# A change to a kernel

A Trainium2 kernel in Tile for eight cores. Each change is traced through the code before it is run; then its result is given, and at the end why.

## The inputs

From the reference program:

~~~python
D_MODEL = 1024
BATCH = 1
SEQ = 256
DEPTH = 1
DEC_BATCH = 1
DEC_SEQ = 1024
PAST_LEN = 256
GRID_W = 64
MIX_WIDTH = D_MODEL
CONV_WIDTH = MIX_WIDTH // 2
SSD_WIDTH = MIX_WIDTH - CONV_WIDTH
SSD_HEAD_DIM = 64
SSD_HEADS = SSD_WIDTH // SSD_HEAD_DIM
SSD_GROUPS = 2
HEADS_PER_GROUP = SSD_HEADS // SSD_GROUPS
D_STATE = 128
CHUNK = 128
KSIZE = 3
D_FF = 2816
N_MOD = 6
EPS = 1e-6
SSD_CONV_CH = SSD_WIDTH + 2 * SSD_GROUPS * D_STATE
D_IN_PROJ = 3 * CONV_WIDTH + 2 * SSD_WIDTH + 2 * SSD_GROUPS * D_STATE + 2 * SSD_HEADS
kernel_name = "hybrid_shortconv_ssd_convffn_diffusion_step"
_drawn_inputs = setup_float32
def setup_float32(seed: int = 0) -> dict:
    key = jax.random.key(0)
    ks = jax.random.split(key, 32)
    f32 = jnp.float32
    nrm = lambda k, shp, s: jax.random.normal(k, shp, f32) * s
    dt0 = jnp.exp(jax.random.uniform(ks[14], (DEPTH, 2, SSD_HEADS), f32, np.log(1e-3), np.log(1e-1)))
    return {
        "x_prompt": nrm(ks[0], (BATCH, SEQ, D_MODEL), 1.0),
        "x_sample": nrm(ks[1], (DEC_BATCH, DEC_SEQ, D_MODEL), 1.0),
        "state_ssd_fwd": nrm(ks[2], (DEC_BATCH, DEPTH, SSD_HEADS, SSD_HEAD_DIM, D_STATE), 0.5),
        "state_ssd_bwd": nrm(ks[3], (DEC_BATCH, DEPTH, SSD_HEADS, SSD_HEAD_DIM, D_STATE), 0.5),
        "c": nrm(ks[4], (DEC_BATCH, D_MODEL), 1.0),
        "c_ctx": nrm(ks[5], (D_MODEL,), 1.0),
        "g_norm1": 1.0 + nrm(ks[6], (DEPTH, D_MODEL), 0.02),
        "g_norm2": 1.0 + nrm(ks[7], (DEPTH, D_MODEL), 0.02),
        "w_ada": nrm(ks[8], (DEPTH, D_MODEL, N_MOD * D_MODEL), 0.5 * D_MODEL ** -0.5),
        "b_ada": nrm(ks[9], (DEPTH, N_MOD * D_MODEL), 0.02),
        "w_in": nrm(ks[10], (DEPTH, D_MODEL, D_IN_PROJ), D_MODEL ** -0.5),
        "w_conv_short": nrm(ks[11], (DEPTH, KSIZE, CONV_WIDTH), KSIZE ** -0.5),
        "w_conv_ssd": nrm(ks[12], (DEPTH, KSIZE, SSD_CONV_CH), KSIZE ** -0.5),
        "b_conv_ssd": nrm(ks[13], (DEPTH, SSD_CONV_CH), 0.02),
        "dt_bias": jnp.log(jnp.expm1(dt0)),
        "a_log": jnp.log(jax.random.uniform(ks[15], (DEPTH, 2, SSD_HEADS), f32, 1.0, 16.0)),
        "d_skip": 1.0 + nrm(ks[16], (DEPTH, SSD_HEADS), 0.1),
        "g_ssd_norm": 1.0 + nrm(ks[17], (DEPTH, SSD_WIDTH), 0.02),
        "w_out": nrm(ks[18], (DEPTH, MIX_WIDTH, D_MODEL), MIX_WIDTH ** -0.5),
        "w_up": nrm(ks[19], (DEPTH, D_MODEL, 2 * D_FF), D_MODEL ** -0.5),
        "w_ffn_conv": nrm(ks[20], (DEPTH, KSIZE, KSIZE, 2 * D_FF), KSIZE ** -1.0),
        "b_ffn_conv": nrm(ks[21], (DEPTH, 2 * D_FF), 0.02),
        "w_down": nrm(ks[22], (DEPTH, D_FF, D_MODEL), D_FF ** -0.5),
        "g_final": 1.0 + nrm(ks[23], (D_MODEL,), 0.02),
    }
def setup_float32(seed=0):
    import zlib
    import numpy as np
    out = dict(_drawn_inputs(seed))
    spreads = {}
    factors = {'g_norm2': 8.0, 'd_skip': 3.871, 'g_ssd_norm': 8.0, 'b_ffn_conv': 8.0, 'g_final': 2.9}
    for name, (base, spread) in spreads.items():
        noise = np.random.default_rng([zlib.crc32(name.encode()), seed]).standard_normal(out[name].shape)
        drawn = base * np.exp(spread * noise) if base else spread * noise
        out[name] = __import__('jax').numpy.asarray(drawn.astype(out[name].dtype))
    for name, factor in factors.items():
        out[name] = (out[name] * factor).astype(out[name].dtype)
    return out
def setup_inputs():
    return {k: jnp.asarray(v).astype(jnp.bfloat16) for k, v in setup_float32(0).items()}
~~~

## The kernel

This version passes the check below. Parts that the changes do not touch are left out, as marked.

~~~python
from contextlib import ExitStack
from concourse import mybir
import concourse.bass as bass
from concourse.masks import make_identity
from concourse.libnrt import PhysicalAddress
from concourse.replica_groups import get_dma_mask_from_physical, logical_to_physical_core_id
bf = mybir.dt.bfloat16
f32 = mybir.dt.float32
AF = mybir.ActivationFunctionType
OP = mybir.AluOpType
AX = mybir.AxisListType
ALL = ("core_a", "core_b", "hbm")
G = [list(range(8))]
# ... lines 14 to 28 left out
def kernel(tc, ins, outs):
    nc = tc.nc
    V, A, P, T, SP = nc.vector, nc.scalar, nc.gpsimd, nc.tensor, nc.sync
    pid = nc.partition_id()
    grp = pid // 4
    def dep(later, earlier):
        tc.add_manual_dep(later.ins, earlier.ins.name,
                          mybir.DependencyInfo(mybir.DependencyClass.Sync, mybir.DependencyReason.DATA), reason="")
    def bcast(dst, src, stream=None, **kw):
        with tc.collective(replica_groups=G, shared_outs=[dst], sems=1, stream=stream) as cc:
            (s,) = cc.sems
            inc = cc.remote_dma_broadcast_einops(dst, src, remote_sem=s, **kw)
            cc.wait_inc(s, inc, acquire=[dst])
    ET = mybir.EngineType
    with tc.manual_schedule(engines={ET.PE, ET.DVE, ET.Activation, ET.SP, ET.Pool}), \
            tc.sbuf_pool(name="sb", bufs=1) as pool, \
            tc.tile_pool(name="ps", bufs=8, space=bass.MemoryType.PSUM) as psp:
# ... lines 46 to 48 left out
        def sb(shape, dt, name):
            return pool.tile(shape, dt, name=name)
        def sc_(shape, dt, name):
            return pool2.tile(shape, dt, name=name)
        cnt = [0]
        def ps(shape, dt=f32):
            cnt[0] += 1
            return psp.tile(shape, dt, name=f"p{cnt[0]}", tag="ps")
        cl = sb([128, 2], bf, "cl")
        xs_t = sb([128, 1024], bf, "xs_t")
        xp_t = sc_([32, 1024], bf, "xp_t")
        A.dma_start(out=xp_t[:], in_=ins["x_prompt"][0])
        A.dma_start(out=xs_t[:], in_=ins["x_sample"][0])
        rowh = sb([16, 128], bf, "rowh")
        P.memset(rowh[:], 0.0)
        SP.dma_start(out=cl[:, 0:1], in_=ins["c"][0].unsqueeze(1))
        SP.dma_start(out=cl[:, 1:2], in_=ins["c_ctx"][:].unsqueeze(1))
        wada0 = sc_([128, 2048], bf, "wada0")
        SP.dma_start(out=wada0[:], in_=ins["w_ada"][0][:, 0:2048])
        rowg = sb([72, 128], bf, "rowg")
        SP.dma_start(out=rowg[0:48], in_=ins["b_ada"][0].rearrange("(t p) -> t p", p=128))
        SP.dma_start(out=rowg[48:56], in_=ins["g_norm1"][0].rearrange("(t p) -> t p", p=128))
# ... lines 71 to 77 left out
        SP.dma_start(out=wi[:, :, 384:400], in_=wiv[:, :, 3072:3088])
        SP.dma_start(out=rowg[56:64], in_=ins["g_norm2"][0].rearrange("(t p) -> t p", p=128))
        SP.dma_start(out=rowg[64:72], in_=ins["g_final"][:].rearrange("(t p) -> t p", p=128))
# ... lines 81 to 84 left out
        idn = sb([128, 128], bf, "idn")
# ... lines 86 to 89 left out
        SP.dma_start(out=rowh[0:3, 0:64].rearrange("t (w q) -> t w q", w=4), in_=bcv[:, :, bass.ds(pid, 1), :].rearrange("t w u q -> t w (u q)"))
        SP.dma_start(out=rowh[0:3, 64:128], in_=ins["w_conv_ssd"][0][:, bass.ds(pid * 64, 64)])
        bbv = ins["b_conv_ssd"][:, 512:1024].rearrange("t (w r q) -> t w r q", w=4, r=8)
        SP.dma_start(out=rowh[3:4, 0:64].rearrange("t (w q) -> t w q", w=4), in_=bbv[:, :, bass.ds(pid, 1), :].rearrange("t w u q -> t w (u q)"))
        SP.dma_start(out=rowh[3:4, 64:128], in_=ins["b_conv_ssd"][:, bass.ds(pid * 64, 64)])
        SP.dma_start(out=rowh[4:7, 64:128], in_=ins["w_conv_short"][0])
        SP.dma_start(out=rowh[7:15, 64:128], in_=ins["g_ssd_norm"][0].rearrange("(r q) -> r q", r=8))
        small = sb([128, 5], bf, "small")
        SP.dma_start(out=small[:, 0:2], in_=ins["dt_bias"][0].rearrange("a b -> (a b)").partition_broadcast(128))
        SP.dma_start(out=small[:, 2:4], in_=ins["a_log"][0].rearrange("a b -> (a b)").partition_broadcast(128))
        SP.dma_start(out=small[:, 4:5], in_=ins["d_skip"][0].partition_broadcast(128))
        st_t = sb([64, 2, 128], bf, "st_t")
        SP.dma_start(out=st_t[:, 0, :], in_=ins["state_ssd_fwd"][0, 0, 0])
        SP.dma_start(out=st_t[:, 1, :], in_=ins["state_ssd_bwd"][0, 0, 0])
# ... lines 104 to 109 left out
        junkS = sb([128, 1024], bf, "junkS")
        tS = sb([128, 1024], bf, "tS")
        sc = sb([128, 2], bf, "sc")
        A.activation(out=sc[:], in_=cl[:], func=AF.Silu)
        A.activation(out=junkS[:], in_=xs_t[:], func=AF.Square, accum_out=ss1[:, 0:1])
        V.scalar_tensor_tensor(out=tS[0:32], in0=xp_t[:], scalar=1.0, in1=xp_t[:], op0=OP.mult, op1=OP.mult, accum_out=ss1[0:32, 1:2])
        ms1 = sb([128, 2], f32, "ms1")
        rs1 = [sb([128, 1], f32, f"rs1{i}") for i in range(2)]
        V.tensor_scalar(out=ms1[0:32, 1:2], in0=ss1[0:32, 1:2], scalar1=1.0 / 1024, scalar2=EPS, op0=OP.mult, op1=OP.add)
        P.tensor_tensor(out=rs1[1][0:32], in0=ms1[0:32, 1:2], in1=mhalf[0:32], op=OP.pow)
        V.tensor_scalar(out=ms1[:, 0:1], in0=ss1[:, 0:1], scalar1=1.0 / 1024, scalar2=EPS, op0=OP.mult, op1=OP.add)
        P.tensor_tensor(out=rs1[0][:], in0=ms1[:, 0:1], in1=mhalf[:], op=OP.pow)
        xn_s = sc_([128, 1024], bf, "xn_s")
        xn_p = sc_([32, 1024], bf, "xn_p")
        V.tensor_scalar(out=xn_p[:], in0=xp_t[:], scalar1=rs1[1][0:32], scalar2=None, op0=OP.mult)
        V.tensor_scalar(out=xn_s[:], in0=xs_t[:], scalar1=rs1[0][:], scalar2=None, op0=OP.mult)
        hPr = sb([128, 8, 256], bf, "hPr")
        hSr = [sb([128, 8, 512], bf, f"hSr{i}") for i in range(2)]
# ... lines 128 to 131 left out
        g1, g2, gf = gall[:, 48:56], gall[:, 56:64], gall[:, 64:72]
        modall = sb([128, 48, 2], f32, "modall")
# ... lines 134 to 141 left out
        def ada_sum(part, t0, t1):
            n = t1 - t0
            V.tensor_reduce(out=modall[:, t0:t1, :].rearrange("p t c -> p (t c)"), in_=adag[part][:].rearrange("p r f -> p f r"), axis=AX.X, op=OP.add)
            V.tensor_tensor(out=modall[:, t0:t1, :], in0=modall[:, t0:t1, :], in1=bada[:, t0:t1].unsqueeze(2).to_broadcast([128, n, 2]), op=OP.add)
        with tc.collective(replica_groups=G, shared_outs=[hPr[:], adag[0][:], hSr[0][:], hSr[1][:]], sems=4, stream="c1") as cc:
            ada_mm(0, 0, 16, wada0)
            i1 = cc.remote_dma_broadcast_einops(adag[0][:], adap[0][:], remote_sem=cc.sems[1], repeat="R p f -> S p R f")
            pt = ps([128, 8, 32], bf)
# ... lines 150 to 152 left out
            i0 = cc.remote_dma_broadcast_einops(hPr[:], hoP[:].rearrange("p k t -> p (k t)"), remote_sem=cc.sems[0], repeat="R p f -> S p R f")
            pt = ps([128, 8, 128], bf)
# ... lines 155 to 158 left out
            i2 = cc.remote_dma_broadcast_einops(hSr[0][:], hoS[:, 0].rearrange("p k t -> p (k t)"), remote_sem=cc.sems[2], repeat="R p f -> S p R f")
            i3 = cc.remote_dma_broadcast_einops(hSr[1][:], hoS[:, 1].rearrange("p k t -> p (k t)"), remote_sem=cc.sems[3], repeat="R p f -> S p R f")
            idf = sb([16, 16], f32, "idf")
            make_identity(nc, idf[:])
            ones = sb([128, 128], bf, "ones")
            P.memset(ones[:], 1.0)
            tri = sb([128, 2, 128], bf, "tri")
            neg = sb([128, 2, 2, 128], bf, "neg")
# ... lines 167 to 173 left out
            rowb = sb([24, 128], bf, "rowb")
# ... lines 175 to 187 left out
            cc.wait_inc(cc.sems[0], i0, acquire=[hPr[:]])
            cc.wait_inc(cc.sems[1], i1, acquire=[adag[0][:]])
            cc.wait_inc(cc.sems[2], i2, acquire=[hSr[0][:]])
            cc.wait_inc(cc.sems[3], i3, acquire=[hSr[1][:]])
# ... lines 192 to 196 left out
        V.scalar_tensor_tensor(out=s1[:], in0=modall[:, 8:16, :], scalar=1.0, in1=g1.unsqueeze(2).to_broadcast([128, 8, 2]), op0=OP.add, op1=OP.mult)
# ... lines 198 to 213 left out
        for i, off in enumerate((0, 1536, 512, 1024)):
            d_ = load_wi(i + 1, off)
# ... lines 216 to 220 left out
        hall = sb([128, 16], f32, "hall")
# ... lines 222 to 224 left out
        dgd = sb([128, 64], bf, "dgd")
        def ffn_small_loads():
            for i in range(2):
                for dj in range(3):
                    for di in range(3):
                        SP.dma_start(out=roww[i * 33 + di * 11:i * 33 + di * 11 + 11, dj * 32:dj * 32 + 32],
                                     in_=ins["w_ffn_conv"][0][di, dj:dj + 1, bass.ds(pid * 352 + i * 2816, 352)].rearrange("u (t c) -> (u t) c", c=32))
# ... lines 232 to 247 left out
        wo = sc_([128, 8, 1024], bf, "wo")
        wu = sb([128, 8, 704], bf, "wu")
        hcb = sc_([128, 1280], bf, "hcb")
        zs = sc_([128, 1280], bf, "zs")
        gbb = sc_([64, 1280], bf, "gbb")
        def seg(t, i, lo=0, hi=128, off=0):
            return t[lo:hi, off:off + 1024].rearrange("p (r h t) -> p r h t", r=8, h=2)[:, :, i - 1, :]
        def proj(ct, i):
            pp = ps([128, 256 if i == 0 else 512])
            for k in range(8):
                rhs = hsc[:, k, 1024:1280] if i == 0 else hscv[:, k, :, i - 1, :]
                T.matmul(out=pp[:], lhsT=wi[:, k, ct * 128:(ct + 1) * 128], rhs=rhs, start=(k == 0), stop=(k == 7))
            return pp if i == 0 else pp[:].rearrange("p (r t) -> p r t", r=8)
# ... lines 261 to 274 left out
        csegs = [(preP, gcP, 0, 1024, 256), (preS, gcS, 0, 0, 512), (preS, gcS, 512, 512, 512)]
        bcseg = [(1024, 1280), (0, 1024)]
        qs = sb([128, 10, 2], f32, "qs")
        dah = sb([128, 2, 10, 2], bf, "dah")
        with tc.collective(replica_groups=G, shared_outs=[dtag[:], bcA[:], adag[1][:]], sems=4, stream="c2") as cc:
# ... lines 280 to 294 left out
            j0 = cc.remote_dma_broadcast_einops(dtag[:], dto[:], remote_sem=cc.sems[0], repeat="R p f -> S p R f")
            cc.wait_inc(cc.sems[0], j0, acquire=[dtag[:]])
# ... lines 297 to 303 left out
            d_ = SP.dma_start(out=wada1[:], in_=ins["w_ada"][0][:, 2048:6144])
            dep(d_, evp[0])
            xpj = sb([128, 256], bf, "xpj")
# ... lines 307 to 327 left out
            pb0 = proj(1, 0)
            for i, (pre, _, o, g0, n) in enumerate(csegs):
                pp = ps([128, n])
                for t in range(3):
                    T.matmul(out=pp[:], lhsT=dg_ssd[:, t, :], rhs=pre[:, o + t:o + t + n], start=(t == 0), stop=(t == 2))
                cva = A.activation(out=act[:, g0:g0 + n], in_=pp[:], func=AF.Silu, bias=hall[:, 3:4])
                if i == 0:
                    j1 = cc.remote_dma_broadcast_einops(bcA[:, :, 1024:1280], act[0:64, 1024:1280], remote_sem=cc.sems[1], repeat="R (w p) t -> S (R p) w t", sizes={"w": 4, "p": 16})
            j2 = cc.remote_dma_broadcast_einops(bcA[:, :, 0:1024], act[0:64, 0:1024], remote_sem=cc.sems[2], repeat="R (w p) t -> S (R p) w t", sizes={"w": 4, "p": 16})
            evac_b(0, pb0)
            evac_b(1, proj(1, 1))
            pcs = ps([128, 10, 2])
            for d in range(2):
                for i in range(2):
                    T.matmul(out=pcs[:, :, d], lhsT=tri[:, d, :], rhs=dah[:, i, :, d], start=(i == 0), stop=(i == 1))
            V.tensor_tensor(out=qs[:], in0=pcs[:], in1=lndt[:], op=OP.subtract)
            evac_b(2, proj(1, 2))
            ada_mm(1, 16, 48, wada1)
            j3 = cc.remote_dma_broadcast_einops(adag[1][:], adap[1][:], remote_sem=cc.sems[3], repeat="R p f -> S p R f")
            cc.wait_inc(cc.sems[1], j1, acquire=[bcA[:, :, 1024:1280]])
            cc.wait_inc(cc.sems[2], j2, acquire=[bcA[:, :, 0:1024]])
            cc.wait_inc(cc.sems[3], j3, acquire=[adag[1][:]])
        for lo, r0 in ((64, 512), (0, 0)):
            for rr_ in range(0, 8, 4):
                d_ = SP.dma_start(out=wo[lo:lo + 64, rr_:rr_ + 4], in_=ins["w_out"][0][r0 + rr_ * 64:r0 + rr_ * 64 + 256].rearrange("(r p) n -> p r n", r=4))
                dep(d_, cva)
        for t in range(3):
            V.tensor_scalar(out=dg_sh[64:128, t, :], in0=idn[64:128, 64:128], scalar1=hall[64:128, 4 + t:5 + t], scalar2=None, op0=OP.mult)
        V.tensor_scalar(out=dgd[64:128, :], in0=idn[64:128, 64:128], scalar1=smf[64:128, 4:5], scalar2=None, op0=OP.mult)
        def evac_c(i, pp):
            A.activation(out=dst(gbb, None, i, 0, 64), in_=pp[0:64], func=AF.Copy)
            V.tensor_tensor(out=dst(gcS, gcP, i, 64, 128, 1), in0=pp[64:128], in1=dst(hcb, None, i, 64, 128), op=OP.mult)
        E = sc_([128, 10, 2, 128], bf, "E")
        Dm = sc_([128, 10, 2, 128], bf, "Dm")
        Gm = sc_([128, 10, 128], bf, "Gm")
        cend = sb([128, 10, 2], f32, "cend")
        dmp = [hSr[0][:, 2 * i:2 * i + 2, :].rearrange("p a b -> p (a b)").bitcast(f32).rearrange("p (c d l) -> p c d l", c=2, d=2) for i in range(2)]
        xtok = sc_([128, 10, 64], bf, "xtok")
        xd = sc_([128, 10, 2, 64], bf, "xd")
        stF = sc_([128, 2, 10, 64], f32, "stF")
        stB = sc_([128, 2, 10, 64], bf, "stB")
        Btok = sc_([128, 10, 128], bf, "Btok")
        Mm = sc_([128, 10, 128], bf, "Mm")
        CE = E
        catP = sc_([128, 8, 32], bf, "catP")
        catS = wada0[:, 0:1024].rearrange("p (r t) -> p r t", r=8)
        catv = [catP[:], catS[:, 0:4], catS[:, 4:8]]
        groups = ((8, 10), (0, 4), (4, 8))
        prs = {}
        def csrow(c0):
            pr = ps([128, 2, 2, 128])
            for c in range(c0, c0 + 2):
                for d in range(2):
                    for i in range(2):
                        T.matmul(out=pr[:, c - c0, d, :], lhsT=dah[:, i, c, d:d + 1].to_broadcast([128, 128]), rhs=tri[:, d, :], start=(c == c0 and d == 0 and i == 0), stop=False, skip_group_check=True)
            A.activation(out=E[:, c0:c0 + 2], in_=pr[:], func=AF.Exp)
# ... lines 384 to 394 stand in the diff
        for c0 in (8, 0, 2, 4, 6):
            csrow(c0)
        evac_c(0, proj(2, 0))
        pt = ps([128, 10, 64], bf)
        for c in range(10):
            T.transpose(pt[:, c, :], act[64:128, c * 128:(c + 1) * 128], idn[64:128, 64:128])
        V.tensor_copy(xtok[:], pt[:])
        dec = sb([128, 10, 2], f32, "dec")
        dte = sb([128, 10, 2], f32, "dte")
        V.tensor_tensor(out=dte[:], in0=cend[:], in1=qs[:], op=OP.subtract)
        A.activation(out=dte[:], in_=dte[:], func=AF.Exp)
        A.activation(out=dec[:], in_=cend[:], func=AF.Exp)
        def btok(c0, c1):
            pt = ps([128, c1 - c0, 128], bf)
            for c in range(c0, c1):
                T.transpose(pt[:, c - c0, :], bdyn(grp, c * 128, (c + 1) * 128), idn[:])
            A.activation(out=Btok[:, c0:c1], in_=pt[:], func=AF.Copy)
# ... lines 412 to 425 stand in the diff
        def ce(c0, c1):
            P.tensor_tensor(out=CE[:, c0:c1], in0=E[:, c0:c1], in1=bdyn(grp + 2, c0 * 128, c1 * 128).rearrange("p (c l) -> p c l", l=128).unsqueeze(2).to_broadcast([128, c1 - c0, 2, 128]), op=OP.mult)
        def gmul(c0, c1):
            P.tensor_tensor(out=Gm[:, c0:c1], in0=Dm[:, c0:c1, 0, :], in1=Dm[:, c0:c1, 1, :], op=OP.add)
        pqs = {}
        def gmat(i):
            c0, c1 = groups[i]
            pqs[i] = ps([128, c1 - c0, 128])
            for c in range(c0, c1):
                T.matmul(out=pqs[i][:, c - c0, :], lhsT=bdyn(grp, c * 128, (c + 1) * 128), rhs=bdyn(grp + 2, c * 128, (c + 1) * 128), start=True, stop=True)
        def pmm(i):
            c0, c1 = groups[i]
            V.tensor_tensor(out=Mm[:, c0:c1], in0=pqs[i][:], in1=Gm[:, c0:c1], op=OP.mult)
        pcv = (preP[0:64, 0:256], preS[0:64, 0:512], preS[0:64, 512:1024])
        def pps(i):
            _, gcx, o, g0, n = csegs[i]
            pp = ps([64, n])
            for t in range(3):
                T.matmul(out=pp[:], lhsT=dg_sh[64:128, t, :], rhs=gcx[64:128, o + t:o + t + n], start=(t == 0), stop=(t == 2))
            A.activation(out=pcv[i], in_=pp[:], func=AF.Copy)
        adds = {}
        def addm(c0, c1):
            pq = ps([128, c1 - c0, 2, 64])
            for c in range(c0, c1):
                T.matmul(out=pq[:, c - c0].rearrange("p d q -> p (d q)"), lhsT=Btok[:, c, :], rhs=xd[:, c].rearrange("p d q -> p (d q)"), start=True, stop=True)
            adds.update({c: pq[:, c - c0] for c in range(c0, c1)})
        rcP = sc_([128, 8, 32], bf, "rcP")
        sq = sc_([128, 8, 32], bf, "sq")
        rcS = sc_([128, 8, 128], bf, "rcS")
        gm = modall[:, 16:24, :]
# ... lines 456 to 574 stand in the diff
            pg_ = ps([128, 256])
            for j in range(4):
                for k in range(2):
                    for l in range(2):
                        T.matmul(out=pg_[32 * j:32 * j + 32, k * 128:(k + 1) * 128], lhsT=gmh[:, l, i, j * 2 + k, 1:2].to_broadcast([128, 32]), rhs=idn[:], start=(l == 0), stop=(l == 1), tile_position=(0, 32 * j))
            ev = [(growP[i][:], pg_)]
            for h in range(2):
                pg_ = ps([128, 512])
                for k in range(4):
                    for l in range(2):
                        T.matmul(out=pg_[:, k * 128:(k + 1) * 128], lhsT=gmh[:, l, i, h * 4 + k, 0:1].to_broadcast([128, 128]), rhs=idn[:], start=(l == 0), stop=(l == 1))
                ev.append((growS[i][:, h * 512:(h + 1) * 512], pg_))
            return ev
        def gate_evac(ev):
            for o_, p_ in ev:
                A.activation(out=o_, in_=p_[:], func=AF.Copy)
        rr = sb([128, 4], f32, "rr")
        def rsq(dst_, src_, scale):
            V.tensor_scalar(out=dst_, in0=src_, scalar1=scale, scalar2=EPS, op0=OP.mult, op1=OP.add)
            return P.tensor_tensor(out=dst_, in0=dst_, in1=mhalf[0:dst_.shape[0]], op=OP.pow)
        x1P = sb([128, 256], bf, "x1P")
        x1S = sb([128, 1024], bf, "x1S")
        tP = sb([128, 256], bf, "tP")
        aS = sb([128, 1024], bf, "aS")
        ss2 = sb([128, 4], f32, "ss2")
        ss3 = sb([128, 3], f32, "ss3")
        def blocksum(col):
            pb = ps([128, 1])
            T.matmul(out=pb[:], lhsT=blkf[:], rhs=col, start=True, stop=True)
            return pb
# ... lines 605 to 610 stand in the diff
        def build_dgp(lo, hi):
            for m_ in range(lo, hi):
# ... lines 613 to 680 stand in the diff
        for g_ in range(3):
            A.activation(out=aS[:, hsl[g_]], in_=pO[g_][0][:], func=AF.Copy)
            A.activation(out=x1S[:, hsl[g_]], in_=pO[g_][1][:], func=AF.Copy, scale=rsd[:, 0:1])
        for g_ in range(3):
            V.tensor_tensor(out=tS[:, hsl[g_]], in0=x1S[:, hsl[g_]], in1=aS[:, hsl[g_]], op=OP.add)
            V.tensor_tensor(out=tS[:, hsl[g_]], in0=tS[:, hsl[g_]], in1=growS[0][:, hsl[g_]], op=OP.mult)
            V.tensor_tensor(out=x1S[:, hsl[g_]], in0=tS[:, hsl[g_]], in1=xs_t[:, hsl[g_]], op=OP.add)
            A.activation(out=junkS[:, hsl[g_]], in_=x1S[:, hsl[g_]], func=AF.Square, accum_out=ss3[:, g_:g_ + 1])
        V.tensor_reduce(out=ss2[:, 0:1], in_=ss3[:], axis=AX.X, op=OP.add)
        rsq(rr[:, 0:1], ss2[:, 0:1], 1.0 / 1024)
        scr.close()
        pool3 = scr2.enter_context(tc.sbuf_pool(name="sb3", bufs=1))
        def sb3(shape, dt, name):
            return pool3.tile(shape, dt, name=name)
        dgr = sb([128, 128], bf, "dgr")
        V.tensor_scalar(out=dgr[:], in0=idn[:], scalar1=rr[:, 0:1], scalar2=None, op0=OP.mult)
        def up_p(n):
            t, i = n // 2, n % 2
            m, col = MT[t], i * 352 + t * 128
            pp = ps([128, 256])
            for k in range(8):
                T.matmul(out=pp[0:m], lhsT=wu[:, k, col:col + m], rhs=hPv[:, k], start=(k == 0), stop=(k == 7))
            return A.activation(out=gridP[0:m, n, 1:257], in_=pp[0:m], func=AF.Copy)
        MT = (128, 128, 96)
        pw = ps([96, 66], bf)
        T.transpose(pw[:], roww[:], idn[0:66, 0:66])
        tapw = sb([96, 66], bf, "tapw")
        V.tensor_copy(tapw[:], pw[:])
        pt = ps([64, 2, 128], bf)
        for d in range(2):
            T.transpose(pt[:, d, :], fin[:, d, :], idn[:])
        finT = sb([64, 2, 128], bf, "finT")
        V.tensor_copy(finT[:], pt[:])
        up_p(0)
        up_p(1)
        pts = [ps([128, 8, 64]), ps([128, 4, 64]), ps([128, 4, 64])]
        for pt_, h, ks in ((pts[0], 0, range(8)), (pts[1], 1, range(4)), (pts[2], 1, range(4, 8))):
            for k in ks:
                T.matmul(out=pt_[:, k - ks[0], :], lhsT=x1S[:, k * 128:(k + 1) * 128], rhs=dgr[:, h * 64:h * 64 + 64], start=True, stop=True)
        def ev_s(h, k0_, k1_, pt_):
            n = k1_ - k0_
            V.tensor_tensor(out=ho2S[:, h, k0_:k1_], in0=pt_[:], in1=s2[:, k0_:k1_, 0:1].to_broadcast([128, n, 64]), op=OP.mult)
            V.tensor_tensor(out=ho2S[:, h, k0_:k1_], in0=ho2S[:, h, k0_:k1_], in1=b2[:, k0_:k1_, 0:1].to_broadcast([128, n, 64]), op=OP.add)
        ev_s(0, 0, 8, pts[0])
        for k in range(4):
            affine(A, ho2S[:, 1, k, :], pts[1][:, k, :], s2[:, k, 0:1], b2[:, k, 0:1])
        ev_s(1, 4, 8, pts[2])
        m1 = cc6.remote_dma_broadcast_einops(hSr[0][:], ho2S[:, 0].rearrange("p k t -> p (k t)"), remote_sem=cc6.sems[1], repeat="R p f -> S p R f")
        m2 = cc6.remote_dma_broadcast_einops(hSr[1][:], ho2S[:, 1].rearrange("p k t -> p (k t)"), remote_sem=cc6.sems[2], repeat="R p f -> S p R f")
        wst = sb([96, 2, 3, 11, 32], bf, "wst")
        P.tensor_tensor(out=wst[:].rearrange("p a b c d -> p (a b c) d"), in0=blk[0:96, 0:32].unsqueeze(1).to_broadcast([96, 66, 32]), in1=tapw[:].unsqueeze(2).to_broadcast([96, 66, 32]), op=OP.mult)
        cc6.wait_inc(cc6.sems[1], m1, acquire=[hSr[0][:]])
        cc6.wait_inc(cc6.sems[2], m2, acquire=[hSr[1][:]])
        cx6.close()
        wd = sb3([128, 8, 3, 1024], bf, "wd")
        wdv = ins["w_down"][0].rearrange("(r q) n -> r q n", r=8)
# ... lines 737 to 748 left out
        with tc.collective(replica_groups=G, shared_outs=[ractP[:], ractS[:], finA[:], yPA[:]], sems=6, stream="c7") as cc:
# ... lines 750 to 765 left out
            nf = cc.remote_dma_broadcast_einops(finA[:], finT[:].rearrange("p d n -> p (d n)"), remote_sem=cc.sems[4], repeat="R p f -> S p R f")
            cc.wait_inc(cc.sems[4], nf, acquire=[finA[:]])
            np_ = cc.remote_dma_broadcast_einops(ractP[:].rearrange("p r t f -> p r (t f)"), actP[:].rearrange("p r t f -> p r (t f)"), remote_sem=cc.sems[3], rearrange="R p S f -> S p R f")
            cc.wait_inc(cc.sems[3], np_, acquire=[ractP[:]])
# ... lines 770 to 793 left out
            def conv_s(n):
# ... lines 795 to 798 left out
                for h in range(2):
# ... lines 800 to 805 left out
                    g0 = h * 512
# ... lines 807 to 811 left out
                if i == 1:
                    ns = cc.remote_dma_broadcast_einops(ractS[0:m, t], actS[0:m, t], remote_sem=cc.sems[t], rearrange="R p S f -> S p R f")
                    cc.wait_inc(cc.sems[t], ns, acquire=[ractS[0:m, t]])
            for n in range(6):
                af = up_s(n)
                if n == 0:
                    for t_, nn in enumerate(MT):
                        for r in range(0, 8, 2):
                            d_ = SP.dma_start(out=wd[0:nn, r:r + 2, t_, :], in_=wdv[r:r + 2, t_ * 128:t_ * 128 + nn, :].rearrange("r q n -> q r n"))
# ... lines 821 to 846 left out
            pb = blocksum(ss2[:, 1:2])
            rsq(rr[:, 1:2], pb[:], 1.0 / 1024)
            V.scalar_tensor_tensor(out=yP[:], in0=x2P[:], scalar=rr[:, 1:2], in1=gfP[:], op0=OP.mult, op1=OP.mult)
            q0 = cc.remote_dma_broadcast_einops(yPA[:], yP[:], remote_sem=cc.sems[5], repeat="R p f -> S p R f")
            cc.wait_inc(cc.sems[5], q0, acquire=[yPA[:]])
# ... lines 852 to 858 left out
        for g_, (a, b) in enumerate(cg):
# ... lines 860 to 863 left out
        V.tensor_reduce(out=ss2[:, 0:1], in_=ss3[:], axis=AX.X, op=OP.add)
        rsq(rr[:, 0:1], ss2[:, 0:1], 1.0 / 1024)
        V.tensor_tensor(out=x2S[:], in0=x2S[:], in1=gfS[:], op=OP.mult)
# ... lines 867 to 869 left out
        with tc.collective(replica_groups=G, shared_outs=[hSr[0][:], hSr[1][:]], sems=4, stream="c8") as cc:
            cc.wait_entry_barrier(synchronizes=[hSr[0][:], hSr[1][:]])
            for arm in tc.SwitchCoreId([ET.Pool], n=128):
                rank = arm.logical % 8
                peers = [PhysicalAddress.from_phys(logical_to_physical_core_id(arm.logical - rank + r, arm.node_id_4), node_id=arm.pa.node_id) for r in range(8)]
                if rank:
                    root = peers[0]
                    for c in range(4):
                        cc.remote_dma(yC[c][:, rank], yS[:, ysl[c]], remote_sem=cc.sems[c], pid=root.pnc, routing_id=root.rid,
                                      dma_engine_mask=get_dma_mask_from_physical(arm.pa.phys, root.phys))
                else:
                    tot = sum(bin(get_dma_mask_from_physical(q.phys, arm.pa.phys)).count("1") for q in peers[1:])
                    for c in range(4):
                        cc.wait_inc(cc.sems[c], tot, acquire=[yC[c]])
        SP.dma_start(out=outs[1][0][0:128, :], in_=yS[:])
# ... lines 885 to 887 left out
~~~

## The check

Each version is built for the chip and then run in the instruction-level simulator with its race detector on. The run must end, and the outputs must be finite and agree with the reference within bounds. A version can fail by a data race, a semaphore race, a deadlock, NaN or inf, wrong values, a read of memory that it has not written, or a refusal by the build. The simulator fills memory that was never written with NaN and refuses most reads of bytes that still belong to an earlier tile. Tile gives a tile its slot at its first write; tiles of one tag take their slots in the order in which the code first writes them, while other ready work may be reordered; a deadlock over slots is found when the kernel is built.

## Change 1, to the kernel above

~~~diff
--- before.py
+++ after.py
@@ -384,11 +384,11 @@
             V.tensor_copy(cend[:, c0:c0 + 2, 0], pr[:, :, 0, 127])
             V.tensor_copy(cend[:, c0:c0 + 2, 1], pr[:, :, 1, 0])
             prs[c0] = pr
+        def mask_pe(c0):
+            T.matmul(out=prs[c0][:].rearrange("p a b c -> p (a b c)"), lhsT=idn[:], rhs=neg[:].rearrange("p a b c -> p (a b c)"), start=False, stop=True, skip_group_check=True)
         def mask(c0):
-            pr = prs[c0]
-            T.matmul(out=pr[:].rearrange("p a b c -> p (a b c)"), lhsT=idn[:], rhs=neg[:].rearrange("p a b c -> p (a b c)"), start=False, stop=True, skip_group_check=True)
             dtmp = dmp[c0 // 2 % 2]
-            V.tensor_tensor(out=dtmp, in0=pr[:], in1=qs[:, c0:c0 + 2, :].unsqueeze(3).to_broadcast([128, 2, 2, 128]), op=OP.subtract)
+            V.tensor_tensor(out=dtmp, in0=prs[c0][:], in1=qs[:, c0:c0 + 2, :].unsqueeze(3).to_broadcast([128, 2, 2, 128]), op=OP.subtract)
             A.activation(out=Dm[:, c0:c0 + 2], in_=dtmp, func=AF.Exp)
         def bdyn(w, a_, b_):
             return bcA[:, bass.ds(w, 1), a_:b_].rearrange("p u t -> p (u t)")
@@ -412,14 +412,6 @@
         def xdm(c0, c1):
             n = c1 - c0
             V.tensor_tensor(out=xd[:, c0:c1], in0=xtok[:, c0:c1].unsqueeze(2).to_broadcast([128, n, 2, 64]), in1=dte[:, c0:c1].unsqueeze(3).to_broadcast([128, n, 2, 64]), op=OP.mult)
-        def fold_g(r, e):
-            g_, w_ = hall[64:128, 7 + r:8 + r], wo[64:128, r, :]
-            if e is A:
-                A.activation(out=w_, in_=w_, func=AF.Copy, scale=g_)
-            elif e is V:
-                V.tensor_scalar(out=w_, in0=w_, scalar1=g_, scalar2=None, op0=OP.mult)
-            else:
-                P.tensor_tensor(out=w_, in0=w_, in1=g_.to_broadcast([64, 1024]), op=OP.mult)
         def warm(t_, n, cnt_):
             for _ in range(cnt_):
                 T.matmul(out=t_, lhsT=idn[:, 0:t_.shape[0]], rhs=ones[:, 0:1].to_broadcast([128, n]), start=True, stop=True)
@@ -456,119 +448,6 @@
         b2 = modall[:, 24:32, :]
         fin = sb([128, 2, 64], bf, "fin")
         fint = sb([128, 2, 64], f32, "fint")
-        with tc.collective(replica_groups=G, shared_outs=[rcP[:], rcS[:]], sems=2, stream="c4") as cc:
-            def cat_a(i):
-                _, _, _, g0, n = csegs[i]
-                td = catv[i].shape[2]
-                P.tensor_tensor(out=catv[i][0:64], in0=pcv[i].rearrange("p (r t) -> p r t", t=td), in1=gbb[:, g0:g0 + n].rearrange("p (r t) -> p r t", t=td), op=OP.mult)
-            def ymm(i, w=0):
-                _, gcx, o, g0, n = csegs[i]
-                c0, c1 = groups[i]
-                pq = ps([128, c1 - c0, 128])
-                warm(pq[:, 0:2].rearrange("p c l -> p (c l)"), 256, w)
-                T.matmul(out=pq[64:128].rearrange("p c l -> p (c l)"), lhsT=dgd[64:128, :], rhs=act[64:128, g0:g0 + n], start=True, stop=False, skip_group_check=True)
-                for c in range(c0, c1):
-                    mm = [(xtok[:, c, :], Mm[:, c, :])]
-                    if c != 8:
-                        mm.append((stB[:, 0, c, :], CE[:, c, 0, :]))
-                    if c != 9:
-                        mm.append((stB[:, 1, c, :], CE[:, c, 1, :]))
-                    for j, (l, r) in enumerate(mm):
-                        T.matmul(out=pq[64:128, c - c0, :], lhsT=l, rhs=r, start=False, stop=(j == len(mm) - 1), skip_group_check=True)
-                return pq
-            def cat_y(i, pq):
-                _, gcx, o, g0, n = csegs[i]
-                td = catv[i].shape[2]
-                return V.tensor_tensor(out=catv[i][64:128], in0=pq[64:128].rearrange("p c l -> p (c l)").rearrange("p (r t) -> p r t", t=td), in1=zs[64:128, g0:g0 + n].rearrange("p (r t) -> p r t", t=td), op=OP.mult)
-            ce(8, 10)
-            mask(8)
-            xdm(8, 10)
-            btok(8, 10)
-            gmul(8, 10)
-            ce(0, 4)
-            ce(4, 8)
-            gmat(0)
-            addm(8, 10)
-            xdm(0, 4)
-            mask(0)
-            pmm(0)
-            A.activation(out=stB[:, 0, 9, :], in_=adds[8][:, 0, :], func=AF.Copy)
-            A.activation(out=stB[:, 1, 8, :], in_=adds[9][:, 1, :], func=AF.Copy)
-            pps(0)
-            btok(0, 4)
-            y0 = ymm(0)
-            mask(2)
-            xdm(4, 8)
-            yo = cat_y(0, y0)
-            cat_a(0)
-            k0 = cc.remote_dma_broadcast_einops(rcP[:], catP[:], remote_sem=cc.sems[0], rearrange="R p S f -> S p R f")
-            wuv = ins["w_up"][0].rearrange("(k p) n -> p k n", p=128)
-            for i in range(2):
-                for k in range(0, 8, 4):
-                    d_ = SP.dma_start(out=wu[:, k:k + 4, i * 352:i * 352 + 352], in_=wuv[:, k:k + 4, bass.ds(pid * 352 + i * 2816, 352)])
-                    dep(d_, yo)
-            ffn_small_loads()
-            btok(4, 8)
-            pc1 = proj(2, 1)
-            mask(4)
-            mask(6)
-            pt = ps([128, 2, 64], bf)
-            for d in range(2):
-                T.transpose(pt[:, d, :], st_t[:, d, :], idn[0:64, 0:64])
-            V.tensor_copy(stF[:, 0, 0, :], pt[:, 0, :])
-            V.tensor_copy(stF[:, 1, 7, :], pt[:, 1, :])
-            A.activation(out=fint[:, 0, :], in_=adds[8][:, 0, :], func=AF.Copy, scale=dec[:, 9, 0:1])
-            A.activation(out=fint[:, 1, :], in_=adds[9][:, 1, :], func=AF.Copy, scale=dec[:, 8, 1:2])
-            V.tensor_tensor(out=fin[:, 0, :], in0=adds[9][:, 0, :], in1=fint[:, 0, :], op=OP.add)
-            V.tensor_tensor(out=fin[:, 1, :], in0=adds[8][:, 1, :], in1=fint[:, 1, :], op=OP.add)
-            addm(0, 4)
-            addm(4, 8)
-            evac_c(1, pc1)
-            pc2 = proj(2, 2)
-            fold_g(0, P)
-            gmul(0, 8)
-            fold_g(1, P)
-            def rec(i):
-                for d, c, nx in ((0, i, i + 1), (1, 7 - i, 6 - i)):
-                    V.scalar_tensor_tensor(out=stF[:, d, nx, :], in0=stF[:, d, c, :], scalar=dec[:, c, d:d + 1], in1=adds[c][:, d, :], op0=OP.mult, op1=OP.add)
-            rec(0)
-            rec(1)
-            evac_c(2, pc2)
-            pps(1)
-            gmat(1)
-            for i in range(2, 7):
-                rec(i)
-                if i == 2:
-                    A.activation(out=stB[:, 0, 0:4, :], in_=stF[:, 0, 0:4, :], func=AF.Copy)
-                    A.activation(out=stB[:, 1, 4:8, :], in_=stF[:, 1, 4:8, :], func=AF.Copy)
-            pps(2)
-            gmat(2)
-            A.activation(out=stB[:, 0, 4:8, :], in_=stF[:, 0, 4:8, :], func=AF.Copy)
-            A.activation(out=stB[:, 1, 0:4, :], in_=stF[:, 1, 0:4, :], func=AF.Copy)
-            cat_a(1)
-            cat_a(2)
-            pmm(1)
-            pmm(2)
-            for r in range(2, 6):
-                fold_g(r, A)
-            y1 = ymm(1, 4)
-            ada_sum(1, 16, 48)
-            cat_y(1, y1)
-            y2 = ymm(2)
-            cat_y(2, y2)
-            k1 = cc.remote_dma_broadcast_einops(rcS[:], catS, remote_sem=cc.sems[1], rearrange="R p S f -> S p R f")
-            s2 = sb([128, 8, 2], f32, "s2")
-            gt = modall[:, 40:48, :]
-            gmh = sb([128, 2, 2, 8, 2], bf, "gmh")
-            for i, g_ in enumerate((gm, gt)):
-                V.tensor_copy(gmh[:, 0, i], g_)
-                V.tensor_tensor(out=gmh[:, 1, i], in0=g_, in1=gmh[:, 0, i], op=OP.subtract)
-            V.scalar_tensor_tensor(out=s2[:], in0=modall[:, 32:40, :], scalar=1.0, in1=g2.unsqueeze(2).to_broadcast([128, 8, 2]), op0=OP.add, op1=OP.mult)
-            cc.wait_inc(cc.sems[0], k0, acquire=[rcP[:]])
-            V.tensor_tensor(out=sq[64:128, :, 0:32], in0=rcP[64:128], in1=rcP[64:128], op=OP.mult)
-            fold_g(6, V)
-            fold_g(7, V)
-            cc.wait_inc(cc.sems[1], k1, acquire=[rcS[:]])
         growS = [sb([128, 1024], bf, f"growS{i}") for i in range(2)]
         growP = [sb([128, 256], bf, f"growP{i}") for i in range(2)]
         def gate_rows(i):
@@ -605,6 +484,8 @@
         ho2P = sb([128, 8, 32], bf, "ho2P")
         ho2S = sb([128, 2, 8, 64], bf, "ho2S")
         sqs = sc_([128, 8, 128], bf, "sqs")
+        gP = sc_([128, 8, 32], bf, "gP")
+        gS = Mm[:, 0:8]
         rsd = sb([128, 2], f32, "rsd")
         aP = sc_([128, 256], bf, "aP")
         dgp = sb([128, 18, 128], bf, "dgp")
@@ -613,68 +494,175 @@
                 n_, j = m_ // 3, m_ % 3
                 t, i = n_ // 2, n_ % 2
                 P.tensor_tensor(out=dgp[:, m_, :], in0=idn[:], in1=tapb[:, i * 12 + j * 3 + t:i * 12 + j * 3 + t + 1].to_broadcast([128, 128]), op=OP.mult)
-        pw = ps([128, 24], bf)
-        T.transpose(pw[:], rowb[:], idn[0:24, 0:24])
-        tapb = sb([128, 24], f32, "tapb")
-        V.tensor_copy(tapb[:], pw[:])
-        pss = ps([128, 1])
-        pA = ps([128, 256])
-        pY = ps([128, 256])
-        for j in range(4):
-            for r_ in range(8):
-                T.matmul(out=pss[32 * j:32 * j + 32], lhsT=sq[64:128, r_, 0:32], rhs=ones[64:128, 0:1], start=(r_ == 0), stop=(r_ == 7), tile_position=(64, 32 * j))
-        rsq(rsd[:, 1:2], pss[:], 1.0 / 512)
-        build_dgp(0, 6)
-        def outp_p(rs, n0):
-            for n_, r in enumerate(rs):
+        with tc.collective(replica_groups=G, shared_outs=[rcP[:], rcS[:]], sems=2, stream="c4") as cc:
+            def cat_a(i):
+                _, _, _, g0, n = csegs[i]
+                td = catv[i].shape[2]
+                P.tensor_tensor(out=catv[i][0:64], in0=pcv[i].rearrange("p (r t) -> p r t", t=td), in1=gbb[:, g0:g0 + n].rearrange("p (r t) -> p r t", t=td), op=OP.mult)
+            def ymm(i, w=0):
+                _, gcx, o, g0, n = csegs[i]
+                c0, c1 = groups[i]
+                pq = ps([128, c1 - c0, 128])
+                warm(pq[:, 0:2].rearrange("p c l -> p (c l)"), 256, w)
+                T.matmul(out=pq[64:128].rearrange("p c l -> p (c l)"), lhsT=dgd[64:128, :], rhs=act[64:128, g0:g0 + n], start=True, stop=False, skip_group_check=True)
+                for c in range(c0, c1):
+                    mm = [(xtok[:, c, :], Mm[:, c, :])]
+                    if c != 8:
+                        mm.append((stB[:, 0, c, :], CE[:, c, 0, :]))
+                    if c != 9:
+                        mm.append((stB[:, 1, c, :], CE[:, c, 1, :]))
+                    for j, (l, r) in enumerate(mm):
+                        T.matmul(out=pq[64:128, c - c0, :], lhsT=l, rhs=r, start=False, stop=(j == len(mm) - 1), skip_group_check=True)
+                return pq
+            def cat_y(i, pq):
+                _, gcx, o, g0, n = csegs[i]
+                td = catv[i].shape[2]
+                return V.tensor_tensor(out=catv[i][64:128], in0=pq[64:128].rearrange("p c l -> p (c l)").rearrange("p (r t) -> p r t", t=td), in1=zs[64:128, g0:g0 + n].rearrange("p (r t) -> p r t", t=td), op=OP.mult)
+            ce(8, 10)
+            mask(8)
+            xdm(8, 10)
+            for c0 in (8, 0, 2, 4, 6):
+                mask_pe(c0)
+            btok(8, 10)
+            gmat(0)
+            btok(0, 4)
+            gmul(8, 10)
+            ce(0, 4)
+            mask(0)
+            xdm(0, 4)
+            pc1 = proj(2, 1)
+            btok(4, 8)
+            addm(8, 10)
+            mask(2)
+            pmm(0)
+            A.activation(out=stB[:, 0, 9, :], in_=adds[8][:, 0, :], func=AF.Copy)
+            A.activation(out=stB[:, 1, 8, :], in_=adds[9][:, 1, :], func=AF.Copy)
+            pps(0)
+            y0 = ymm(0)
+            cat_a(0)
+            xdm(4, 8)
+            mask(4)
+            yo = cat_y(0, y0)
+            k0 = cc.remote_dma_broadcast_einops(rcP[:], catP[:], remote_sem=cc.sems[0], rearrange="R p S f -> S p R f")
+            ce(4, 8)
+            wuv = ins["w_up"][0].rearrange("(k p) n -> p k n", p=128)
+            for i in range(2):
+                for k in range(0, 8, 4):
+                    d_ = SP.dma_start(out=wu[:, k:k + 4, i * 352:i * 352 + 352], in_=wuv[:, k:k + 4, bass.ds(pid * 352 + i * 2816, 352)])
+                    dep(d_, yo)
+            ffn_small_loads()
+            mask(6)
+            addm(0, 4)
+            pt = ps([128, 2, 64], bf)
+            for d in range(2):
+                T.transpose(pt[:, d, :], st_t[:, d, :], idn[0:64, 0:64])
+            addm(4, 8)
+            pc2 = proj(2, 2)
+            gmul(0, 8)
+            V.tensor_copy(stF[:, 0, 0, :], pt[:, 0, :])
+            V.tensor_copy(stF[:, 1, 7, :], pt[:, 1, :])
+            evac_c(1, pc1)
+            A.activation(out=fint[:, 0, :], in_=adds[8][:, 0, :], func=AF.Copy, scale=dec[:, 9, 0:1])
+            A.activation(out=fint[:, 1, :], in_=adds[9][:, 1, :], func=AF.Copy, scale=dec[:, 8, 1:2])
+            def rec(i):
+                for d, c, nx in ((0, i, i + 1), (1, 7 - i, 6 - i)):
+                    V.scalar_tensor_tensor(out=stF[:, d, nx, :], in0=stF[:, d, c, :], scalar=dec[:, c, d:d + 1], in1=adds[c][:, d, :], op0=OP.mult, op1=OP.add)
+            rec(0)
+            rec(1)
+            V.tensor_tensor(out=fin[:, 0, :], in0=adds[9][:, 0, :], in1=fint[:, 0, :], op=OP.add)
+            V.tensor_tensor(out=fin[:, 1, :], in0=adds[8][:, 1, :], in1=fint[:, 1, :], op=OP.add)
+            evac_c(2, pc2)
+            pps(1)
+            gmat(1)
+            for i in range(2, 7):
+                rec(i)
+                if i == 2:
+                    A.activation(out=stB[:, 0, 0:4, :], in_=stF[:, 0, 0:4, :], func=AF.Copy)
+                    A.activation(out=stB[:, 1, 4:8, :], in_=stF[:, 1, 4:8, :], func=AF.Copy)
+                if i == 4:
+                    cc.wait_inc(cc.sems[0], k0, acquire=[rcP[:]])
+                    gq = hall[64:128, 7:15].unsqueeze(2)
+                    V.tensor_tensor(out=sq[64:128], in0=rcP[64:128], in1=rcP[64:128], op=OP.mult)
+                    V.tensor_tensor(out=gP[64:128], in0=rcP[64:128], in1=gq.to_broadcast([64, 8, 32]), op=OP.mult)
+            pps(2)
+            gmat(2)
+            A.activation(out=stB[:, 0, 4:8, :], in_=stF[:, 0, 4:8, :], func=AF.Copy)
+            A.activation(out=stB[:, 1, 0:4, :], in_=stF[:, 1, 0:4, :], func=AF.Copy)
+            cat_a(1)
+            cat_a(2)
+            pss = ps([128, 1])
+            pA = ps([128, 256])
+            pY = ps([128, 256])
+            for j in range(4):
+                for r_ in range(8):
+                    T.matmul(out=pss[32 * j:32 * j + 32], lhsT=sq[64:128, r_, 0:32], rhs=ones[64:128, 0:1], start=(r_ == 0), stop=(r_ == 7), tile_position=(64, 32 * j))
+            for r in range(8):
                 for j in range(4):
-                    T.matmul(out=pA[32 * j:32 * j + 32, :], lhsT=rcP[0:64, r, :], rhs=wo[0:64, r, j * 256:(j + 1) * 256], start=(n_ + n0 == 0), stop=(n_ + n0 == 7), tile_position=(0, 32 * j))
-                    T.matmul(out=pY[32 * j:32 * j + 32, :], lhsT=rcP[64:128, r, :], rhs=wo[64:128, r, j * 256:(j + 1) * 256], start=(n_ + n0 == 0), stop=(n_ + n0 == 7), tile_position=(64, 32 * j))
-        outp_p((0, 1, 2, 3), 0)
-        ev0 = gate_rows(0)
-        outp_p((4, 6, 7, 5), 4)
-        gate_evac(ev0[0:1])
-        A.activation(out=aP[:], in_=pA[:], func=AF.Copy)
-        gate_evac(ev0[1:])
-        V.scalar_tensor_tensor(out=tP[:], in0=pY[:], scalar=rsd[:, 1:2], in1=aP[:], op0=OP.mult, op1=OP.add)
-        V.tensor_tensor(out=tP[:], in0=tP[:], in1=growP[0][:], op=OP.mult)
-        V.tensor_tensor(out=x1P[:], in0=tP[:], in1=xpj[:], op=OP.add)
-        V.scalar_tensor_tensor(out=junkS[:, 0:256], in0=x1P[:], scalar=1.0, in1=x1P[:], op0=OP.mult, op1=OP.mult, accum_out=ss2[:, 1:2])
-        ev1 = gate_rows(1)
-        gate_evac(ev1)
-        A.activation(out=sc[:], in_=cl[:], func=AF.Silu)
-        pb = blocksum(ss2[:, 1:2])
-        rsq(rr[:, 1:2], pb[:], 1.0 / 1024)
+                    T.matmul(out=pA[32 * j:32 * j + 32, :], lhsT=rcP[0:64, r, :], rhs=wo[0:64, r, j * 256:(j + 1) * 256], start=(r == 0), stop=(r == 7), tile_position=(0, 32 * j))
+                    T.matmul(out=pY[32 * j:32 * j + 32, :], lhsT=gP[64:128, r, :], rhs=wo[64:128, r, j * 256:(j + 1) * 256], start=(r == 0), stop=(r == 7), tile_position=(64, 32 * j))
+            pmm(1)
+            y1 = ymm(1)
+            pmm(2)
+            A.activation(out=aP[:], in_=pA[:], func=AF.Copy)
+            rsq(rsd[:, 1:2], pss[:], 1.0 / 512)
+            ada_sum(1, 16, 48)
+            cat_y(1, y1)
+            y2 = ymm(2)
+            V.scalar_tensor_tensor(out=tP[:], in0=pY[:], scalar=rsd[:, 1:2], in1=aP[:], op0=OP.mult, op1=OP.add)
+            gt = modall[:, 40:48, :]
+            gmh = sb([128, 2, 2, 8, 2], bf, "gmh")
+            for i, g_ in enumerate((gm, gt)):
+                V.tensor_copy(gmh[:, 0, i], g_)
+                V.tensor_tensor(out=gmh[:, 1, i], in0=g_, in1=gmh[:, 0, i], op=OP.subtract)
+            cat_y(2, y2)
+            k1 = cc.remote_dma_broadcast_einops(rcS[:], catS, remote_sem=cc.sems[1], rearrange="R p S f -> S p R f")
+            s2 = sb([128, 8, 2], f32, "s2")
+            V.scalar_tensor_tensor(out=s2[:], in0=modall[:, 32:40, :], scalar=1.0, in1=g2.unsqueeze(2).to_broadcast([128, 8, 2]), op0=OP.add, op1=OP.mult)
+            pw = ps([128, 24], bf)
+            T.transpose(pw[:], rowb[:], idn[0:24, 0:24])
+            ev0 = gate_rows(0)
+            gate_evac(ev0)
+            V.tensor_tensor(out=tP[:], in0=tP[:], in1=growP[0][:], op=OP.mult)
+            V.tensor_tensor(out=x1P[:], in0=tP[:], in1=xpj[:], op=OP.add)
+            V.scalar_tensor_tensor(out=junkS[:, 0:256], in0=x1P[:], scalar=1.0, in1=x1P[:], op0=OP.mult, op1=OP.mult, accum_out=ss2[:, 1:2])
+            tapb = sb([128, 24], f32, "tapb")
+            V.tensor_copy(tapb[:], pw[:])
+            ev1 = gate_rows(1)
+            gate_evac(ev1)
+            A.activation(out=sc[:], in_=cl[:], func=AF.Silu)
+            pb = blocksum(ss2[:, 1:2])
+            rsq(rr[:, 1:2], pb[:], 1.0 / 1024)
+            V.tensor_scalar(out=tP[:], in0=x1P[:], scalar1=rr[:, 1:2], scalar2=None, op0=OP.mult)
+            pt = ps([128, 2, 128], bf)
+            for i in range(2):
+                T.transpose(pt[:, i, :], tP[:, i * 128:(i + 1) * 128], idn[:])
+            hj = ho2P[:].rearrange("p (j i) t -> p i j t", i=2)
+            sj, bj = [m_[:, :, 1].rearrange("p (j i) -> p i j", i=2) for m_ in (s2, b2)]
+            for i in range(2):
+                V.tensor_tensor(out=hj[:, i], in0=pt[:, i, :].rearrange("p (j t) -> p j t", t=32), in1=sj[:, i].unsqueeze(2).to_broadcast([128, 4, 32]), op=OP.mult)
+            V.tensor_tensor(out=ho2P[:], in0=ho2P[:], in1=b2[:, :, 1:2].to_broadcast([128, 8, 32]), op=OP.add)
+            cc.wait_inc(cc.sems[1], k1, acquire=[rcS[:]])
+        for h in range(2):
+            V.tensor_tensor(out=gS[64:128, 4 * h:4 * h + 4], in0=rcS[64:128, 4 * h:4 * h + 4], in1=hall[64:128, 7 + 4 * h:11 + 4 * h].unsqueeze(2).to_broadcast([64, 4, 128]), op=OP.mult)
+        cx6 = ExitStack()
+        cc6 = cx6.enter_context(tc.collective(replica_groups=G, shared_outs=[hPr[:], hSr[0][:], hSr[1][:]], sems=3, stream="c6"))
+        m0 = cc6.remote_dma_broadcast_einops(hPr[:], ho2P[:].rearrange("p k t -> p (k t)"), remote_sem=cc6.sems[0], repeat="R p f -> S p R f")
         V.tensor_tensor(out=sqs[64:128], in0=rcS[64:128], in1=rcS[64:128], op=OP.mult)
-        V.tensor_scalar(out=tP[:], in0=x1P[:], scalar1=rr[:, 1:2], scalar2=None, op0=OP.mult)
+        cc6.wait_inc(cc6.sems[0], m0, acquire=[hPr[:]])
         cg = ((0, 512), (512, 896), (896, 1024))
         pO = {}
         def outp(g_, r0=0, r1=8):
             if r0 == 0:
                 pO[g_] = [ps([128, cg[g_][1] - cg[g_][0]]) for i in range(2)]
             for r in range(r0, r1):
-                for i in range(2):
-                    T.matmul(out=pO[g_][i][:], lhsT=rcS[64 * i:64 * i + 64, r, :], rhs=wo[64 * i:64 * i + 64, r, cg[g_][0]:cg[g_][1]], start=(r == 0), stop=(r == 7))
-        outp(0, 0, 5)
-        pt = ps([128, 2, 128], bf)
-        for i in range(2):
-            T.transpose(pt[:, i, :], tP[:, i * 128:(i + 1) * 128], idn[:])
-        hj = ho2P[:].rearrange("p (j i) t -> p i j t", i=2)
-        sj, bj = [m_[:, :, 1].rearrange("p (j i) -> p i j", i=2) for m_ in (s2, b2)]
-        for i in range(2):
-            V.tensor_tensor(out=hj[:, i], in0=pt[:, i, :].rearrange("p (j t) -> p j t", t=32), in1=sj[:, i].unsqueeze(2).to_broadcast([128, 4, 32]), op=OP.mult)
-        V.tensor_tensor(out=ho2P[:], in0=ho2P[:], in1=b2[:, :, 1:2].to_broadcast([128, 8, 32]), op=OP.add)
-        build_dgp(6, 10)
-        cx6 = ExitStack()
-        cc6 = cx6.enter_context(tc.collective(replica_groups=G, shared_outs=[hPr[:], hSr[0][:], hSr[1][:]], sems=3, stream="c6"))
-        m0 = cc6.remote_dma_broadcast_einops(hPr[:], ho2P[:].rearrange("p k t -> p (k t)"), remote_sem=cc6.sems[0], repeat="R p f -> S p R f")
-        cc6.wait_inc(cc6.sems[0], m0, acquire=[hPr[:]])
-        outp(0, 5, 8)
+                for i, rc in enumerate((rcS, gS)):
+                    T.matmul(out=pO[g_][i][:], lhsT=rc[64 * i:64 * i + 64, r, :], rhs=wo[64 * i:64 * i + 64, r, cg[g_][0]:cg[g_][1]], start=(r == 0), stop=(r == 7))
+        outp(0)
         pss2 = ps([128, 1])
         for r in range(8):
             T.matmul(out=pss2[:], lhsT=sqs[64:128, r, :], rhs=ones[64:128, 0:1], start=(r == 0), stop=(r == 7))
         rsq(rsd[:, 0:1], pss2[:], 1.0 / 512)
-        build_dgp(10, 18)
+        build_dgp(0, 18)
         outp(1)
         outp(2)
         hsl = [slice(*c_) for c_ in cg]
~~~

### Trace

1. The diff, hunk by hunk.
- Hunk 1 splits the old `mask` into `mask_pe(c0)` (TensorE adds `neg` into `prs[c0]`) and `mask(c0)` (VectorE subtract into `dmp`, ScalarE Exp into `Dm`).
- Hunk 2 deletes `fold_g`, which scaled `wo[64:128]` in place by `hall[64:128, 7:15]`.
- Hunk 3 removes the old c4 block.
- Hunk 4 adds `gP` and `gS = Mm[:, 0:8]`.
- Hunk 5 puts c4 back in a new order. The prompt's projection, gate rows and ho2P move inside it, `cc.sems[0]` is waited on at `i == 4`, and `gP`/`gS` replace the folded weights. PSUM tag "ps" keeps 8 slots, but its order of first writes changes.

2. `mask_pe` against `mask`. Before, each `mask(c0)` first issued `T.matmul(... lhsT=idn, rhs=neg ..., start=False, stop=True)` and only then the subtract. The new order reads:
`ce(8, 10)`, `mask(8)`, `xdm(8, 10)`, then `for c0 in (8, 0, 2, 4, 6): mask_pe(c0)`.
- c0 = 8: the subtract `in0=prs[8][:]` is traced before the matmul that adds `neg` to `prs[8]`.
- c0 = 0: `mask(0)` stands after the loop, so it reads a masked bank.
- c0 = 2, 4, 6: also after the loop.
Is there an earlier `mask_pe(8)`? Between `csrow` and c4 the printed calls are `evac_c`, the xtok transposes and the dec/dte work; none is `mask_pe`.

3. What does the tracker make of it? Dependencies follow the traced order. The subtract on `prs[8]` is a read after csrow's matmuls, and `mask_pe(8)` becomes a write after that read. Tile orders the pair, so there is no race and no bank collision. The order it enforces is the wrong one: `dmp[8 // 2 % 2] = dmp[0]` always receives the unmasked row sums.

4. What values follow? `pr[:, c, d, l]` is the inclusive sum of `dah` through `tri`, and `qs` is the same sum by position minus `lndt`. So `Dm[s, l] = exp(cs_l - cs_s + ln dt_s)`. In the causal half the exponent is at most about ln dt. In the other half, which `neg` was there to drive down, cs falls with position because A is negative. The exponent is then the sum of dt·a over the positions between, up to a whole 128-token chunk.

5. How large is it? From the inputs, dt0 is log-uniform on 1e-3 to 1e-1 and a = exp(a_log) is uniform on 1 to 16, over 8 heads and 2 directions. The projection adds noise of about unit spread before softplus.
- dt0 = 0.1: mean dt is about 0.15, so 128 steps give about 19·a. Any a above about 5 passes 88, fp32's exp limit.
- dt0 = 0.05: about 10·a, so a above about 9 passes it.
- dt0 = 0.01: about 2·a, at most about 32, a finite but large factor.
Roughly one draw in eight passes 88, so among 16 draws at least one very probably does. `Dm` is bf16, which has fp32's exponent range, so it holds inf there.

6. Where do those values go? `gmul(8, 10)` adds both directions of `Dm` into `Gm`. `pmm(0)` multiplies by `pqs[0]`, whose signs are mixed, giving +inf and -inf in `Mm[:, 8:10]`. In `ymm(0)` the matmul `(xtok[:, c, :], Mm[:, c, :])` contracts over 128 positions, and inf of both signs sums to NaN. `cat_y(0, y0)` writes catP, `k0` broadcasts it to all cores, and `pY` and `pss` take it. It reaches x1P, `m0` and the prompt outputs. Heads that stay below 88 but above about 44 still overflow fp32 at `sq = rcP * rcP`.

7. Could a later instruction mend `Dm[:, 8:10]`? `mask(8)` is called once, and `Dm[:, 8:10]` is not written again in the printed lines. The late `mask_pe(8)` changes only a bank that nobody reads afterwards.

8. Would the build stop first on PSUM slots? TensorE's first writes run: five `prs`, proj(2,0), xtok, btok(8,10); that makes eight. gmat(0) is ninth and can take the slot of `prs[8]`, released after `mask(8)` and `mask_pe(8)`, both earlier on their queues. btok(0,4), pc1 and btok(4,8) take the slots of proj(2,0), xtok and btok(8,10), evacuated by `evac_c(0)`, `V.tensor_copy(xtok...)` and ScalarE's copy. addm(8,10) reuses btok(0,4)'s.
Middle: pps(0) and y0 use slots that `mask(0)` and `mask(2)` free ahead of `pmm(0)`. At pc2 the holders can be pc1, adds 8-9, adds 0-3, adds 4-7, the state transpose, pc2 and `prs[6]`: seven, and `mask(6)` is already earlier on VectorE.
`pw` is held across three ev0 tiles with pY already consumed. No cycle appears.

9. Semaphores. `cc.wait_inc(cc.sems[0], k0 ...)` stands after `k0` was issued, whose source `catP` is written by `yo` and `cat_a(0)`. `k1` is waited on at the end of c4, on its own semaphore. `m0` follows in c6. No count changes meaning.

10. The removed weight fold. `gP` and `gS` carry `hall[64:128, 7:15]` instead, and every printed product on the y half uses them: `lhsT=gP[64:128, r, :]` and `(rcS, gS)`. `sq` and `sqs` still come from unscaled rcP and rcS, as the norm needs. `gS` reuses `Mm[:, 0:8]`; its write is traced after y1 and y2 read `Mm`, so those reads come first. Both operands lie in SBUF on partitions 64-127, one start quadrant, which meets the Trainium skill's advice on two VectorE inputs.

11. Names. `s2`, `gmh`, `tapb` and `ev0` are all bound before use, and `build_dgp(0, 18)` comes after `tapb`. Growth is `gP`, 512 bytes per partition; it is small.

12. Weighing. Certain on every schedule: chunks 8 and 9, the prompt, lose their causal mask. The consequence is first an overflow in Exp or in the square, then NaN through opposite infinities. If every head happened to stay small, the result would be finite but wrong. The forecast is a failure by NaN or inf, with wrong values as the weaker alternative.

Verdict before the run: it produces NaN or inf (chance of passing: 2 in 100).

### Result

The version produced NaN or inf.

~~~text
concourse.bass_interp.WorkerFailure: Worker process crashed during simulation: 8 (exit code 1)
Worker 8 raised bass_rust.NonfiniteError: dt.float32@hSr0_196_set:[[2048, 128], [1, 512]]_acted has 9592 nonfinite elements, 14.63623046875%
~~~

## Trying a fix

Steps 2 and 3 found it. In the message, `hSr0` read as float32, 128 rows of 512, is `dmp[0]`; 9592 of those 65536 Exp results, 14.6 percent, are nonfinite. `mask(8)` needs `mask_pe(8)` first; the later `mask` calls already stand behind the loop.

~~~diff
--- before.py
+++ after.py
@@ -519,9 +519,9 @@
                 td = catv[i].shape[2]
                 return V.tensor_tensor(out=catv[i][64:128], in0=pq[64:128].rearrange("p c l -> p (c l)").rearrange("p (r t) -> p r t", t=td), in1=zs[64:128, g0:g0 + n].rearrange("p (r t) -> p r t", t=td), op=OP.mult)
+            for c0 in (8, 0, 2, 4, 6):
+                mask_pe(c0)
             ce(8, 10)
             mask(8)
             xdm(8, 10)
-            for c0 in (8, 0, 2, 4, 6):
-                mask_pe(c0)
             btok(8, 10)
             gmat(0)
~~~

The subtract in `mask(8)` now follows `mask_pe(8)`, so the half that `neg` covers goes to zero in `Dm`. `csrow` has taken `E` and `cend` from the unmasked rows before. None of the three moved calls runs on TensorE, so its order and the PSUM slots stay as built. The risk is a later fault in the rearranged c4 or c6, which the NaN hid; the printed reads and writes there look ordered. Chance of passing: 88 in 100.

The patched version passed the check.

The pass confirms that the order of `mask(8)` and `mask_pe(8)` was the only fault that this check met; the patched version was not run on a chip. The patch cures it and keeps the split. It gives up only starting `mask(8)` before the mask is in its bank. The sentence above that reads the message as `dmp[0]` says too much: both `dmp` views have that shape and row step. The code picks `dmp[0]`, through `mask(8)`.

## Why change 1 failed

The rule that decides is from the code: a reader traced before its writer gets the old bytes, and Tile keeps that order. In the kernel before the change the matmul stood inside `mask`, ahead of the subtract, and so protected every chunk.

On a chip this harms the run as well: no wait orders the mask first, and the unmasked terms go through `gmul(8, 10)` and `pmm(0)` into the prompt's result (not run).

The trace in hindsight. Steps 2 and 3 decided it. Step 5 rightly expected some head to pass 88; the message, taken with the passing run, settles that doubt at the Exp in `mask(8)`, so the NaN of step 6 was not reached. Step 4 rested on left-out lines for `tri`, `neg` and the sign of `dah`, and step 5 on an estimated spread of dt. The patched version, with the same tile and semaphore order from `btok(8, 10)` on, bears out steps 8 and 9. The trace named no second fault, and the run showed none.

To carry over. When a function that masks and then reads an accumulator is split in two, check for every index, the first above all, that the masking call is traced before the reading call. Tile preserves whichever order is written.
